# RWKV mixer: driving the value projection, the last key-tile work and the preparation of the first scan units from one loop

A Trainium2 kernel in Tile, reviewed for correctness before it was run.

## The reference

~~~python
import math
import jax
import jax.numpy as jnp
from jax import lax
import numpy as np
D_MODEL = 1024
BATCH = 1
SEQ = 1024
DEPTH = 2
CONV_WIDTH_MIX = D_MODEL // 2
CONV_GROUPS = 8
CONV_K = 3
DIFF_HEADS = 4
DIFF_HEAD_DIM = 64
DIFF_WIDTH = DIFF_HEADS * 2 * DIFF_HEAD_DIM
IN_WIDTH = 3 * CONV_WIDTH_MIX + 3 * DIFF_WIDTH
SPLITS = [CONV_WIDTH_MIX, 2 * CONV_WIDTH_MIX, 3 * CONV_WIDTH_MIX,
          3 * CONV_WIDTH_MIX + DIFF_WIDTH, 3 * CONV_WIDTH_MIX + 2 * DIFF_WIDTH]
Q_BLOCK = 128
ROPE_THETA = 10000.0
SUBLN_EPS = 1e-5
RWKV_HEAD = 64
RWKV_HEADS = D_MODEL // RWKV_HEAD
LORA_DECAY = 64
LORA_AAA = 64
LORA_MV = 32
LORA_GATE = 160
GN_EPS = 64e-5
D_FF = 2816
FFN_CONV_K = 3
DN_ALPHA = (2 * DEPTH) ** 0.25
DN_BETA = (8 * DEPTH) ** -0.25
LN_EPS = 1e-5
N_EVEN = (DEPTH + 1) // 2
N_ODD = DEPTH // 2
kernel_name = 'hybrid_shortconv_diffattn_rwkv7_deepnorm'
def layer_norm(x, g, b):
    xf = x.astype(jnp.float32)
    mu = jnp.mean(xf, -1, keepdims=True)
    var = jnp.mean(jnp.square(xf - mu), -1, keepdims=True)
    return ((xf - mu) * lax.rsqrt(var + LN_EPS) * g + b).astype(x.dtype)
def causal_dwconv(u, w):
    K, C = w.shape
    return lax.conv_general_dilated(
        u, w[:, None, :].astype(u.dtype), window_strides=(1,), padding=[(K - 1, 0)],
        dimension_numbers=('NWC', 'WIO', 'NWC'), feature_group_count=C)
def rope_tables(T, dim):
    inv = 1.0 / (ROPE_THETA ** (jnp.arange(0, dim, 2, dtype=jnp.float32) / dim))
    ang = jnp.arange(T, dtype=jnp.float32)[:, None] * inv[None, :]
    return jnp.cos(ang), jnp.sin(ang)
def apply_rope(x, cos, sin):
    c = cos[None, :, None, :]
    s = sin[None, :, None, :]
    x1, x2 = jnp.split(x, 2, axis=-1)
    return jnp.concatenate([x1 * c - x2 * s, x2 * c + x1 * s], axis=-1).astype(x.dtype)
def diff_attention(q, k, v, lam):
    T = q.shape[3]
    scale = DIFF_HEAD_DIM ** -0.5
    outs = []
    for i in range(T // Q_BLOCK):
        s0 = i * Q_BLOCK
        e = s0 + Q_BLOCK
        s = jnp.einsum('bhmqd,bhmkd->bhmqk', q[:, :, :, s0:e], k[:, :, :, :e],
                       preferred_element_type=jnp.float32) * scale
        mask = jnp.arange(e)[None, :] <= jnp.arange(s0, e)[:, None]
        p = jax.nn.softmax(jnp.where(mask, s, -jnp.inf), axis=-1)
        a = p[:, :, 0] - lam * p[:, :, 1]
        outs.append(jnp.einsum('bhqk,bhkd->bhqd', a.astype(v.dtype), v[:, :, :e]))
    return jnp.concatenate(outs, axis=2)
def even_mixer(x, w_in, conv_w, lam_q1, lam_k1, lam_q2, lam_k2, subln_g, w_out,
               lam_init, cos, sin):
    B, T, _ = x.shape
    h = x @ w_in
    gb, gc, xin, q, k, v = jnp.split(h, SPLITS, axis=-1)
    y_a = gb * causal_dwconv(gc * xin, conv_w)
    q = apply_rope(q.reshape(B, T, 2 * DIFF_HEADS, DIFF_HEAD_DIM), cos, sin)
    k = apply_rope(k.reshape(B, T, 2 * DIFF_HEADS, DIFF_HEAD_DIM), cos, sin)
    qh = q.reshape(B, T, DIFF_HEADS, 2, DIFF_HEAD_DIM).transpose(0, 2, 3, 1, 4)
    kh = k.reshape(B, T, DIFF_HEADS, 2, DIFF_HEAD_DIM).transpose(0, 2, 3, 1, 4)
    vh = v.reshape(B, T, DIFF_HEADS, 2 * DIFF_HEAD_DIM).transpose(0, 2, 1, 3)
    lam = (jnp.exp(jnp.sum(lam_q1.astype(jnp.float32) * lam_k1.astype(jnp.float32)))
           - jnp.exp(jnp.sum(lam_q2.astype(jnp.float32) * lam_k2.astype(jnp.float32)))
           + lam_init)
    o = diff_attention(qh, kh, vh, lam).astype(jnp.float32)
    o = o * lax.rsqrt(jnp.mean(jnp.square(o), -1, keepdims=True) + SUBLN_EPS) * subln_g
    o = o * (1.0 - lam_init)
    y_b = o.transpose(0, 2, 1, 3).reshape(B, T, DIFF_WIDTH).astype(x.dtype)
    return jnp.concatenate([y_a, y_b], axis=-1) @ w_out
def wkv7_scan(r, w, k, v, a, b):
    B, T, H, N = r.shape
    def step(S, inp):
        r_t, w_t, k_t, v_t, a_t, b_t = inp
        sa = jnp.einsum('bhvk,bhk->bhv', S, a_t)
        S = S * w_t[:, :, None, :] + sa[..., None] * b_t[:, :, None, :] + v_t[..., None] * k_t[:, :, None, :]
        return S, jnp.einsum('bhvk,bhk->bhv', S, r_t)
    xs = tuple(jnp.moveaxis(t.astype(jnp.float32), 1, 0) for t in (r, w, k, v, a, b))
    _, o = lax.scan(step, jnp.zeros((B, H, N, N), jnp.float32), xs)
    return jnp.moveaxis(o, 0, 1)
def rwkv7_time_mix(x, mix, w_r, w_k, w_v, w_o, w0, w1, w2, a0, a1, a2, g1, g2,
                   k_k, k_a, r_k, gn_g, gn_b, v_first, vres):
    B, T, C = x.shape
    H, N = RWKV_HEADS, RWKV_HEAD
    xx = jnp.pad(x, ((0, 0), (1, 0), (0, 0)))[:, :-1] - x
    xr, xw, xk, xv, xa, xg = [x + xx * mix[i] for i in range(6)]
    r = xr @ w_r
    k = xk @ w_k
    v = xv @ w_v
    w_log = -jax.nn.softplus(-(w0 + jnp.tanh(xw @ w1) @ w2)) - 0.5
    decay = jnp.exp(-jnp.exp(w_log.astype(jnp.float32)))
    if vres is None:
        v_first = v
    else:
        v0, v1, v2 = vres
        v = v + (v_first - v) * jax.nn.sigmoid(v0 + (xv @ v1) @ v2)
    a = jax.nn.sigmoid(a0 + (xa @ a1) @ a2)
    g = jax.nn.sigmoid(xg @ g1) @ g2
    kk = (k * k_k).astype(jnp.float32).reshape(B, T, H, N)
    kk = kk / jnp.maximum(jnp.sqrt(jnp.sum(jnp.square(kk), -1, keepdims=True)), 1e-12)
    k = k * (1 + (a - 1) * k_a)
    rh = r.reshape(B, T, H, N)
    kh = k.reshape(B, T, H, N)
    vh = v.reshape(B, T, H, N)
    ah = a.astype(jnp.float32).reshape(B, T, H, N)
    o = wkv7_scan(rh, decay.reshape(B, T, H, N), kh, vh, -kk, kk * ah)
    mu = jnp.mean(o, -1, keepdims=True)
    var = jnp.mean(jnp.square(o - mu), -1, keepdims=True)
    o = ((o - mu) * lax.rsqrt(var + GN_EPS)).reshape(B, T, C) * gn_g + gn_b
    bonus = jnp.sum((rh * kh * r_k).astype(jnp.float32), -1, keepdims=True) * vh.astype(jnp.float32)
    o = (o + bonus.reshape(B, T, C)).astype(x.dtype)
    return (o * g) @ w_o, v_first
def conv_glu_ffn(x, w_up, conv_w, conv_b, w_down):
    h = causal_dwconv(x @ w_up, conv_w) + conv_b
    gate, up = jnp.split(h, 2, axis=-1)
    return (jax.nn.silu(gate) * up) @ w_down
def setup_inputs(seed: int = 0) -> dict:
    key = jax.random.key(seed)
    ks = iter(jax.random.split(key, 48))
    f32 = jnp.float32
    D = D_MODEL
    def nrm(shape, scale):
        return jax.random.normal(next(ks), shape, f32) * scale
    def unif(shape, lo, hi):
        return jax.random.uniform(next(ks), shape, f32, lo, hi)
    x = nrm((BATCH, SEQ, D), 1.0)
    col_scale = jnp.concatenate([
        jnp.ones((2 * CONV_WIDTH_MIX,), f32), jnp.full((CONV_WIDTH_MIX,), DN_BETA, f32),
        jnp.ones((2 * DIFF_WIDTH,), f32), jnp.full((DIFF_WIDTH,), DN_BETA, f32)])
    ev_w_in = nrm((N_EVEN, D, IN_WIDTH), D ** -0.5) * col_scale
    ev_conv_w = nrm((N_EVEN, CONV_K, CONV_WIDTH_MIX), CONV_K ** -0.5)
    ev_lam_q1 = nrm((N_EVEN, DIFF_HEAD_DIM), 0.1)
    ev_lam_k1 = nrm((N_EVEN, DIFF_HEAD_DIM), 0.1)
    ev_lam_q2 = nrm((N_EVEN, DIFF_HEAD_DIM), 0.1)
    ev_lam_k2 = nrm((N_EVEN, DIFF_HEAD_DIM), 0.1)
    ev_subln_g = 1.0 + nrm((N_EVEN, 2 * DIFF_HEAD_DIM), 0.02)
    ev_w_out = nrm((N_EVEN, D, D), D ** -0.5 * DN_BETA)
    rw_mix = unif((N_ODD, 6, D), 0.0, 1.0)
    rw_w_r = nrm((N_ODD, D, D), D ** -0.5)
    rw_w_k = nrm((N_ODD, D, D), D ** -0.5)
    rw_w_v = nrm((N_ODD, D, D), D ** -0.5 * DN_BETA)
    rw_w_o = nrm((N_ODD, D, D), D ** -0.5 * DN_BETA)
    rw_w0 = unif((N_ODD, D), -5.0, 0.5)
    rw_w1 = nrm((N_ODD, D, LORA_DECAY), D ** -0.5)
    rw_w2 = nrm((N_ODD, LORA_DECAY, D), 0.1 * LORA_DECAY ** -0.5)
    rw_a0 = nrm((N_ODD, D), 0.1)
    rw_a1 = nrm((N_ODD, D, LORA_AAA), D ** -0.5)
    rw_a2 = nrm((N_ODD, LORA_AAA, D), 0.5 * LORA_AAA ** -0.5)
    rw_g1 = nrm((N_ODD, D, LORA_GATE), D ** -0.5)
    rw_g2 = nrm((N_ODD, LORA_GATE, D), LORA_GATE ** -0.5)
    rw_k_k = 0.85 + nrm((N_ODD, D), 0.02)
    rw_k_a = 1.0 + nrm((N_ODD, D), 0.02)
    rw_r_k = -0.04 + nrm((N_ODD, RWKV_HEADS, RWKV_HEAD), 0.02)
    rw_gn_g = 1.0 + nrm((N_ODD, D), 0.02)
    rw_gn_b = nrm((N_ODD, D), 0.02)
    rw_v0 = nrm((N_ODD - 1, D), 0.1)
    rw_v1 = nrm((N_ODD - 1, D, LORA_MV), D ** -0.5)
    rw_v2 = nrm((N_ODD - 1, LORA_MV, D), 0.5 * LORA_MV ** -0.5)
    ffn_w_up = nrm((DEPTH, D, 2 * D_FF), D ** -0.5 * DN_BETA)
    ffn_conv_w = nrm((DEPTH, FFN_CONV_K, 2 * D_FF), FFN_CONV_K ** -0.5)
    ffn_conv_b = nrm((DEPTH, 2 * D_FF), 0.02)
    ffn_w_down = nrm((DEPTH, D_FF, D), D_FF ** -0.5 * DN_BETA)
    ln1_g = 1.0 + nrm((DEPTH, D), 0.02)
    ln1_b = nrm((DEPTH, D), 0.02)
    ln2_g = 1.0 + nrm((DEPTH, D), 0.02)
    ln2_b = nrm((DEPTH, D), 0.02)
    return {
        'x': x,
        'ev_w_in': ev_w_in, 'ev_conv_w': ev_conv_w,
        'ev_lam_q1': ev_lam_q1, 'ev_lam_k1': ev_lam_k1, 'ev_lam_q2': ev_lam_q2, 'ev_lam_k2': ev_lam_k2,
        'ev_subln_g': ev_subln_g, 'ev_w_out': ev_w_out,
        'rw_mix': rw_mix, 'rw_w_r': rw_w_r, 'rw_w_k': rw_w_k, 'rw_w_v': rw_w_v, 'rw_w_o': rw_w_o,
        'rw_w0': rw_w0, 'rw_w1': rw_w1, 'rw_w2': rw_w2,
        'rw_a0': rw_a0, 'rw_a1': rw_a1, 'rw_a2': rw_a2,
        'rw_g1': rw_g1, 'rw_g2': rw_g2,
        'rw_k_k': rw_k_k, 'rw_k_a': rw_k_a, 'rw_r_k': rw_r_k,
        'rw_gn_g': rw_gn_g, 'rw_gn_b': rw_gn_b,
        'rw_v0': rw_v0, 'rw_v1': rw_v1, 'rw_v2': rw_v2,
        'ffn_w_up': ffn_w_up, 'ffn_conv_w': ffn_conv_w, 'ffn_conv_b': ffn_conv_b, 'ffn_w_down': ffn_w_down,
        'ln1_g': ln1_g, 'ln1_b': ln1_b, 'ln2_g': ln2_g, 'ln2_b': ln2_b,
    }
def reference(x, ev_w_in, ev_conv_w, ev_lam_q1, ev_lam_k1, ev_lam_q2, ev_lam_k2,
              ev_subln_g, ev_w_out,
              rw_mix, rw_w_r, rw_w_k, rw_w_v, rw_w_o, rw_w0, rw_w1, rw_w2,
              rw_a0, rw_a1, rw_a2, rw_g1, rw_g2, rw_k_k, rw_k_a, rw_r_k,
              rw_gn_g, rw_gn_b, rw_v0, rw_v1, rw_v2,
              ffn_w_up, ffn_conv_w, ffn_conv_b, ffn_w_down,
              ln1_g, ln1_b, ln2_g, ln2_b):
    T = x.shape[1]
    cos, sin = rope_tables(T, DIFF_HEAD_DIM)
    v_first = None
    for l in range(DEPTH):
        if l % 2 == 0:
            i = l // 2
            lam_init = 0.8 - 0.6 * math.exp(-0.3 * l)
            y = even_mixer(x, ev_w_in[i], ev_conv_w[i], ev_lam_q1[i], ev_lam_k1[i],
                           ev_lam_q2[i], ev_lam_k2[i], ev_subln_g[i], ev_w_out[i],
                           lam_init, cos, sin)
        else:
            j = l // 2
            vres = None if j == 0 else (rw_v0[j - 1], rw_v1[j - 1], rw_v2[j - 1])
            y, v_first = rwkv7_time_mix(
                x, rw_mix[j], rw_w_r[j], rw_w_k[j], rw_w_v[j], rw_w_o[j],
                rw_w0[j], rw_w1[j], rw_w2[j], rw_a0[j], rw_a1[j], rw_a2[j],
                rw_g1[j], rw_g2[j], rw_k_k[j], rw_k_a[j], rw_r_k[j],
                rw_gn_g[j], rw_gn_b[j], v_first, vres)
        x = layer_norm(DN_ALPHA * x + y, ln1_g[l], ln1_b[l])
        f = conv_glu_ffn(x, ffn_w_up[l], ffn_conv_w[l], ffn_conv_b[l], ffn_w_down[l])
        x = layer_norm(DN_ALPHA * x + f, ln2_g[l], ln2_b[l])
    return x
_drawn_inputs = setup_inputs
def setup_inputs(seed=0):
    import zlib
    import numpy as np
    out = dict(_drawn_inputs(seed))
    spreads = {}
    factors = {'ev_lam_q1': 8.0,
     'ev_lam_k1': 7.33,
     'ev_lam_q2': 8.0,
     'ev_lam_k2': 3.353,
     'ev_subln_g': 8.0,
     'rw_w1': 8.0,
     'rw_w2': 8.0,
     'rw_a0': 7.664,
     'rw_k_k': 21.447,
     'rw_k_a': 8.0,
     'rw_r_k': 8.0,
     'rw_gn_g': 25.444,
     'rw_gn_b': 26.005,
     'ffn_conv_b': 8.0}
    for name, (base, spread) in spreads.items():
        noise = np.random.default_rng([zlib.crc32(name.encode()), seed]).standard_normal(out[name].shape)
        drawn = base * np.exp(spread * noise) if base else spread * noise
        out[name] = jnp.asarray(drawn.astype(out[name].dtype))
    for name, factor in factors.items():
        out[name] = (out[name] * factor).astype(out[name].dtype)
    return out
~~~

## The kernel before

This version produced NaN or inf:

~~~text
NonfiniteError: aS1_8686 has 16384 nan elements, 50%
~~~

Parts that the change does not touch are left out, as marked.

~~~python
import itertools
import math
from contextlib import ExitStack
import numpy as np
import concourse.bass as bass
import concourse.tile as tile
from concourse import mybir
from concourse._compat import with_exitstack
F32 = mybir.dt.float32
F32R = mybir.dt.float32r
AF = mybir.ActivationFunctionType
ALU = mybir.AluOpType
AX = mybir.AxisListType
P = 128
T = 1024
D = 1024
KT = D // P
FF = 2816
NC = FF // P
ALPHA = 4.0 ** 0.25
LN_EPS = 1e-5
GN_EPS = 64e-5
SUB_EPS = 1e-5
LAM_INIT = 0.8 - 0.6 * math.exp(-0.0)
DECAY_C = math.exp(-0.5)
NEG = -1.0e30
AHEAD = 1500
LEAD = 2
FILL0 = (1, 1, 1, 1, 2, 2, 2, 2)
LOADS = (2, 0, 0, 6)
OPS = (1, 2, 2, 2, 0, 2, 2, 3)
# ... lines 32 to 43 left out
NPAR = _n
class Kern:
    def __init__(self, ctx, tc, ins, out):
# ... lines 47 to 50 left out
        self.pu = ctx.enter_context(tc.tile_pool(name="pu", bufs=40))
        self.pw = ctx.enter_context(tc.tile_pool(name="pw", bufs=6))
        self.pr = ctx.enter_context(tc.tile_pool(name="pr", bufs=2))
        self.ph = ctx.enter_context(tc.tile_pool(name="ph", bufs=2))
        self.ps = ctx.enter_context(tc.tile_pool(name="ps", bufs=4))
        self.pc = ctx.enter_context(tc.tile_pool(name="pc", bufs=1))
        self.pA = ctx.enter_context(tc.tile_pool(name="pA", bufs=2, space=bass.MemoryType.PSUM))
        self.pB = ctx.enter_context(tc.tile_pool(name="pB", bufs=4, space=bass.MemoryType.PSUM))
        self.pd = ctx.enter_context(tc.tile_pool(name="pd", bufs=1, space=bass.MemoryType.DRAM))
        self.par = self.pc.tile([P, NPAR], F32, name="par")
        self.ident = self.pc.tile([P, P], F32, name="ident")
        self.mhalf = self.pc.tile([P, 16], F32, name="mhalf")
# ... lines 63 to 66 left out
    def U(self, s="u", dt=F32, shape=(P, 1024)):
        return self.pu.tile(list(shape), dt, tag="u", name=self.nm(s))
    def W(self, s="w", dt=F32R):
        return self.pw.tile([P, 1024], dt, tag="w", name=self.nm(s))
    def RAW(self, s="raw"):
        return self.pr.tile([P, 1024], F32, tag="raw", name=self.nm(s))
    def H(self, s="h"):
        return self.ph.tile([P, 512], F32, tag="h", name=self.nm(s))
    def S(self, w, s="s", tag=None, bufs=None):
        kw = {"bufs": bufs} if bufs else {}
        return self.ps.tile([P, w], F32, tag=tag or f"s{w}", name=self.nm(s), **kw)
    def A(self, s="psA"):
        return self.pA.tile([P, 1024], F32, tag="A", name=self.nm(s))
    def B(self, s="psB"):
        return self.pB.tile([P, 512], F32, tag="B", name=self.nm(s))
# ... lines 82 to 223 left out
    def out_proj(self, w, yhl, resid, tail, in_w=(0, 1, 7), eng=None):
# ... lines 225 to 229 left out
        for t in range(8):
            for dh in range(2):
                ds_ = slice(dh * 512, dh * 512 + 512)
                ps = self.B("op")
                for kt in range(KT):
                    yh, yl = yhl(kt, t)
                    if dh == 0 and kt == 4:
                        r = self.U("res")
                        nc.sync.dma_start(r, resid[t])
# ... lines 239 to 243 left out
    def mixer0(self, then):
# ... lines 245 to 259 left out
        mneg = self.pc.tile([P, P], F32, tag="sq", name="mneg")
        ones = self.pc.tile([P, 1], F32, name="ones")
# ... lines 262 to 265 left out
        subg = self.pc.tile([P, 1], F32, name="subg")
        nc.gpsimd.tensor_scalar(subg, self.pc_("subg"), 1.0 - LAM_INIT, 0.0, ALU.mult, ALU.add)
        lam = self.pc.tile([P, 4], F32, name="lam")
# ... lines 269 to 281 left out
        yS = [self.pd.tile([P, T], F32, name=f"yS{i}") for i in range(KT - 1)]
# ... lines 283 to 347 left out
        def scores(hd, i):
            L = (i + 1) * P
# ... lines 350 to 372 left out
        def turn(hd, i, p):
            qp, sub = i // 2, i % 2
            ng = (2 * qp + 1) // 4 + 1
            if sub == 0:
                ats[hd, qp] = ([self.U("ath", F32R) for _ in range(ng)], [self.U("atl", F32R) for _ in range(ng)])
            at = ats[hd, qp]
            for g in range((i + 4) // 4):
                n = min(4, i + 1 - g * 4)
                ps = self.B("at")
                for j in range(n):
                    nc.tensor.transpose(ps[:, j * P:j * P + P], p[:, (g * 4 + j) * P:(g * 4 + j + 1) * P], self.ident)
                psv = ps.rearrange("p (j q) -> p j q", q=P)[:, :n, :]
                hv = at[0][g].rearrange("p (j q) -> p j q", q=256)[:, :n, sub * P:sub * P + P]
                lv = at[1][g].rearrange("p (j q) -> p j q", q=256)[:, :n, sub * P:sub * P + P]
                nc.scalar.copy(hv, psv)
                nc.vector.tensor_sub(lv, psv, hv.bitcast(F32))
        def values(hd, qp):
            at = ats[hd, qp]
            vh, vl = vt[hd]
            ps = self.B("oT")
            nj = 2 * qp + 2
            for j in range(nj):
                o = 0 if j < nj - 1 else P
                js = slice(j * P, j * P + P)
                g, b = j // 4, (j % 4) * 256
                self.mm3(ps[:, o:256], vh[:, js], vl[:, js], at[0][g][:, b + o:b + 256], at[1][g][:, b + o:b + 256], j == 0, j == nj - 1)
            if qp == 0:
                yb[hd] = self.U("ot")
# ... lines 401 to 507 left out
    def rwkv(self, xf, then):
# ... lines 509 to 512 left out
        der = pc.tile([P, 80], F32, name="der")
# ... lines 514 to 520 left out
        ind = pc.tile([P, 2], F32, name="ind")
        nc.sync.dma_start(ind, ins["ind"])
        blk = pc.tile([P, P], F32, tag="sq", name="blk")
        nc.sync.dma_start(blk, ins["blk"])
        msk = pc.tile([P, P], F32, name="msk")
        nc.sync.dma_start(msk, ins["msk"])
        gc = pc.tile([P, 2, 2, 2, 16], F32, name="gc")
        gateS = [pd.tile([4, P, T], F32, name=f"gateS{i}") for i in range(2)]
        rTS = [pd.tile([P, T], F32, name=f"rTS{i}") for i in range(8)]
        boS = [pd.tile([P, T], F32, name=f"boS{i}") for i in range(8)]
        xfS = [pd.tile([P, T], F32, name=f"xfS{i}") for i in range(8)]
        for kt in range(KT):
            nc.sync.dma_start(xfS[kt], xf[kt])
        bvS = [pd.tile([4, P, T], F32, name=f"bvS{i}") for i in range(2)]
        vS = [pd.tile([8, P, 512], F32, name=f"vS{i}") for i in range(2)]
        aS, rS = ([pd.tile([4, P, T], F32, name=f"{n}S{i}") for i in range(2)] for n in "ar")
        bkS = [pd.tile([4, P, 2 * T], F32, name=f"bkS{i}") for i in range(2)]
# ... lines 538 to 585 left out
        gfS = [pd.tile([P, T], F32, name=f"gfS{i}") for i in range(2)]
# ... lines 587 to 667 left out
        wks = []
        for ct, at in project(xs, ins["wr"], r_evac, True):
            if at != "t":
                drain(lo, 2)
            if (ct, at) == (5, "m"):
                drain(kops, 2)
            if at == "t" and ct >= LEAD:
                drain(kops, 1)
            if at == "t" and ct in (1, KT - 2):
                wks.append(load_w(ins["wk"], len(wks)))
        drain(lo)
# ... lines 679 to 719 left out
        nc.sync.dma_start(cmask, ins["cmask"].broadcast_to([P, T]))
        xv, wvs, parts = [[], []], [], {}
        ch = lambda ap: ap.rearrange("p (c s) -> p c s", s=64)
        ch2 = lambda ap: ap.rearrange("p (c a s) -> p c a s", a=2, s=64)
# ... lines 724 to 792 left out
        def k_pre(ct):
            psk = []
            parts[ct] = (psk, k_evac(ct, psk))
            drain(parts[ct][1], 1)
        def k_step(ct, psk):
            parts[ct][0].append(psk)
            drain(parts[ct][1], 1)
            if ct and ct != 6:
                drain(parts[ct - 1][1])
        vops = spread(xv, 3, xfS)
        for ct, at in project(xk, ins["wk"], k_step, ws=wks):
            if at == "m":
                k_pre(ct)
                if ct > 1:
                    drain(parts[ct - 1][1], 1)
            if at == "t":
                if ct == 0:
                    drain(parts[5][1], 1)
                if ct == 2:
                    drain(parts[5][1])
                if ct in (3, 5):
                    k_pre((ct + 9) // 2)
# ... lines 815 to 844 left out
        ST = pc.tile([P, 2, 256], F32, name="ST")
        nc.gpsimd.memset(ST, 0.0)
        YS = [[pd.tile([P, 1024], F32, name=f"YS{q}_{i}") for i in range(2)] for q in range(4)]
        mbc = [msk[:, j * 64:j * 64 + 64].rearrange("p (o b t) -> p o b t", o=1, b=1).broadcast_to([P, 2, 4, 64]) for j in range(2)]
        Z = [self.W("z", F32) for _ in range(2)]
# ... lines 850 to 865 left out
        def prepare1(q, g, u):
            XS = []
            tD = pd.tile([2, 32, 32, 32], F32, name=self.nm("tD"))
# ... lines 869 to 871 left out
                for i in range(2):
                    pv = chunk_products(bk, zv, i)
                    nc.vector.tensor_mul(xs[:, i * 512:i * 512 + 512].rearrange("p (h c t) -> p h c t", h=2, t=64), pv, mbc[0])
                    if i == 1:
                        xv = xs.rearrange("p (h t) -> p h t", t=64)
                        for b in range(2):
                            nc.sync.dma_start(tD[b, s * 16:s * 16 + 16].rearrange("h s t -> s h t"), xv[s * 64 + b * 32:s * 64 + b * 32 + 32, :, b * 32:b * 32 + 32])
                    yield
                XS.append(xs)
            u["XS"] = XS
            G = self.U("G")
            tDf = tD.rearrange("b h s t -> (b h) (s t)")
            nc.sync.dma_start(G[0:64, :], tDf)
            nc.sync.dma_start(G[64:128, :], tDf)
            yield
            R = self.W("R", F32)
            Gv = G.rearrange("p (s t) -> p s t", t=32)
            Rv = R[:, :512].rearrange("p (j t) -> p j t", t=32)
            for pa in range(2):
                nc.vector.tensor_copy(Rv[half(pa)], G[half(pa), :].rearrange("p (j a t) -> p j a t", a=2, t=32)[:, :, pa, :])
            for r in range(1, 31):
                nj, nt = (r + 1) // 2, 31 - r
                tv = R[:, 512:512 + nj * nt].rearrange("p (j t) -> p j t", t=nt)
                nc.vector.tensor_tensor(tv, Rv[:, :nj, r:r + 1].broadcast_to([P, nj, nt]),
                                        Gv[:, r:r + 1, r + 1:].broadcast_to([P, nj, nt]), op=ALU.mult)
                nc.vector.tensor_add(Rv[:, :nj, r + 1:], Rv[:, :nj, r + 1:], tv)
                if r in (8, 16):
                    yield
            for pa in range(2):
                nc.vector.memset(R[half(pa), :512][:, pa::34], 1.0)
            nc.vector.tensor_copy(G[:, :512].rearrange("p (t j) -> p t j", j=16), Rv.rearrange("p j t -> p t j"))
            tT = pd.tile([2, 32, 16, 2, 32], F32, name=self.nm("tT"))
            tU = pd.tile([32, 32, 32], F32, name=self.nm("tU"))
            for pa in range(2):
                nc.sync.dma_start(tT[:, :, :, pa, :].rearrange("b h j t -> (b h) j t"), Rv[half(pa)])
                nc.sync.dma_start(tU[:, :, pa * 16:pa * 16 + 16], G[pa * 64:pa * 64 + 32, :512].rearrange("p (t j) -> p t j", j=16))
            u["tT"], u["tU"] = tT, tU
            yield
        def prepare3(q, g, u):
            AR, BKT = [], []
            for s in range(2):
                ar, bt = self.U("ar"), self.U("bkt")
                bk, zv = chunk_operands(q, g, s, 1)
                for i in range(2):
                    pv = chunk_products(bk, zv, i)
                    ad = ar[:, i * 512:i * 512 + 512].rearrange("p (h c t) -> p h c t", h=2, t=64)
                    nc.scalar.copy(ad, pv)
                    nc.gpsimd.tensor_tensor(ad, ad, mbc[1], op=ALU.mult)
                    pt = self.B("bt")
                    for c in range(4):
                        nc.tensor.transpose(pt[:, c * P:c * P + P], bk[:, i * 512 + c * P:i * 512 + c * P + P], self.ident)
                    nc.scalar.copy(bt[:, i * 512:i * 512 + 512], pt)
                    yield
                AR.append(ar)
                BKT.append(bt)
            u["AR"], u["BKT"] = AR, BKT
        def prepare2(q, g, u):
            XS, tT, tU = u["XS"], u["tT"], u["tU"]
            TT = self.U("TT")
            tv = TT.rearrange("p (h t) -> p h t", t=64)
            for s in range(2):
                nc.gpsimd.memset(tv[64 * s + 32:64 * s + 64, :, 0:32], 0.0)
                for b in range(2):
                    nc.sync.dma_start(tv[64 * s + 32 * b:64 * s + 32 * b + 32, :, b * 32:b * 32 + 32],
                                      tT[b, s * 16:s * 16 + 16].rearrange("h j a t -> (j a) h t"))
                nc.sync.dma_start(XS[s].rearrange("p (h t) -> p h t", t=64)[s * 64:s * 64 + 32, :, 0:32],
                                  tU[s * 16:s * 16 + 16].rearrange("h t j -> t h j"))
            u["TT"] = TT
            yield
            pt = self.B("mg")
            pm = self.H("pm")
            lo = [slice(64 * s, 64 * s + 32) for s in range(2)]
            hi = [slice(64 * s + 32, 64 * s + 64) for s in range(2)]
            for h in range(16):
                for s in range(2):
                    a = XS[s][:, h * 64:h * 64 + 64]
                    nc.tensor.matmul(pt[hi[s], h * 32:h * 32 + 32], a[lo[s], 32:64], a[lo[s], 0:32], start=True, stop=True)
            for s in range(2):
                nc.vector.tensor_copy(pm[hi[s], :].rearrange("p (h j a) -> p h j a", a=2, j=16), pt[hi[s], :512].rearrange("p (h a j) -> p h j a", a=2, j=16))
            yield
            pt = self.B("mg")
            for h in range(16):
                for s in range(2):
                    nc.tensor.matmul(pt[lo[s], h * 32:h * 32 + 32], pm[hi[s], h * 32:h * 32 + 32], TT[hi[s], h * 64 + 32:h * 64 + 64], start=True, stop=True)
            for s in range(2):
                nc.scalar.copy(tv[lo[s], :, 32:64], pt[lo[s], :].rearrange("p (h t) -> p h t", t=32))
            yield
            XV = []
            RB = self.U("rb")
            for s in range(2):
                pairs = lambda S: S[g][2 * s:2 * s + 2, :, q * 256:q * 256 + 256].rearrange("i (h p) t -> p (i h) t", h=2)
                nc.sync.dma_start(XS[s][half(s), :].rearrange("p (n t) -> p n t", n=4), pairs(aS))
                xv = self.U("xv")
                nc.sync.dma_start(xv[half(1 - s), :].rearrange("p (c v) -> p c v", c=4),
                                  vS[g][2 * q:2 * q + 2, :, s * 256:s * 256 + 256].rearrange("t (a s) v -> s (t a) v", a=2))
                nc.sync.dma_start(RB[half(s), :].rearrange("p (n t) -> p n t", n=4), pairs(rS))
                XV.append(xv)
            u["XV"], u["RB"] = XV, RB
            yield
        hot = lambda: self.tc.high_priority(AHEAD)
        heads = [(n, s, half(s), ((n // 2) * 8 + (n % 2) * 4) * 64, (n // 2) * 512 + (n % 2) * 64) for n in range(4) for s in range(2)]
        def chunks(work, pump):
            ps_ = self.A("sq")
            po_ = self.B("po")
            at = []
            for w, (i, c) in enumerate(work):
                (q, g), u = units[i], U_[i]
                if c == 0:
                    u["O"] = self.U("O")
                    for s in range(2):
                        nc.scalar.copy(u["XV"][s][half(s), 0:256], ST[half(s), g, :])
                at.append((q, g, u, c, ps_[:, w * 512:w * 512 + 512], po_[:, w * 256:w * 256 + 256]))
            xss = []
            with hot():
                for q, g, u, c, ps, po in at:
                    for n, s, F, o, _ in heads:
                        nc.tensor.matmul(ps[F, n * 64:n * 64 + 64], u["XS"][s][:, o + c * 64:o + c * 64 + 64], u["XV"][s][:, c * 256 + n * 64:c * 256 + n * 64 + 64], start=True, stop=True)
                    xs = self.S(256, "xs")
                    nc.scalar.copy(xs, ps[:, 0:256])
                    xss.append(xs)
            for w, (q, g, u, c, ps, po) in enumerate(at):
                for n, s, F, _, _ in heads:
                    nc.tensor.matmul(po[F, n * 64:n * 64 + 64], u["RB"][F, n * 256 + c * 64:n * 256 + c * 64 + 64], u["XV"][s][F, c * 256 + n * 64:c * 256 + n * 64 + 64], start=w == 0 and n == 0, stop=False)
            pump()
            with hot():
                for (q, g, u, c, ps, po), xs in zip(at, xss):
                    for n, s, F, o, _ in heads:
                        nc.tensor.matmul(ps[F, 256 + n * 64:320 + n * 64], u["TT"][F, o + c * 64:o + c * 64 + 64], xs[F, n * 64:n * 64 + 64], start=True, stop=True)
                    for s in range(2):
                        nc.scalar.copy(u["XV"][s][half(s), c * 256:c * 256 + 256], ps[half(s), 256:512])
            pump()
            with hot():
                for q, g, u, c, ps, po in at:
                    if q == 3 and c == 3:
                        continue
                    for n, s, F, _, o in heads:
                        nc.tensor.matmul(ps[F, n * 64:n * 64 + 64], u["BKT"][s][:, o + c * P:o + c * P + 64], u["XV"][s][:, c * 256 + n * 64:c * 256 + n * 64 + 64], start=True, stop=True)
                    sm = self.S(256, "sm")
                    nc.vector.tensor_add(sm, ps[:, 0:256], ST[:, g, :])
                    gv = lambda F: gc[F, g, :, :, 4 * q + c:4 * q + c + 1].rearrange("p a h o -> p (a h) o").broadcast_to([F.stop - F.start, 4, 64])
                    v4 = lambda ap: ap.rearrange("p (n v) -> p n v", v=64)
                    if c < 3:
                        for s in range(2):
                            F = half(s)
                            nc.vector.tensor_tensor(v4(u["XV"][s][F, c * 256 + 256:c * 256 + 512]), v4(sm[F, :]), gv(F), op=ALU.mult)
                    eng = nc.gpsimd if c < 3 else nc.vector
                    eng.tensor_tensor(v4(ST[:, g, :]), v4(sm), gv(slice(0, P)), op=ALU.mult)
            pump()
            for w, (q, g, u, c, ps, po) in enumerate(at):
                for n, s, F, o, _ in heads:
                    nc.tensor.matmul(po[F, n * 64:n * 64 + 64], u["AR"][s][:, o + c * 64:o + c * 64 + 64], u["XV"][s][:, c * 256 + n * 64:c * 256 + n * 64 + 64], start=False, stop=w == len(at) - 1 and n == 3)
            for q, g, u, c, ps, po in at:
                nc.scalar.copy(u["O"][:, c * 256:c * 256 + 256], po)
            pump()
        def finish(q, g, O):
            Ov = O.rearrange("p (h v) -> p h v", v=64)
            mu = self.S(16, "gmu")
            nc.vector.tensor_reduce(mu, Ov, axis=AX.X, op=ALU.add)
            nc.vector.tensor_scalar(mu, mu, 1.0 / 64, None, ALU.mult)
            bc = lambda t: t.rearrange("p (h o) -> p h o", o=1).broadcast_to([P, 16, 64])
            nc.vector.tensor_tensor(Ov, Ov, bc(mu), op=ALU.subtract)
            yield
            Y = self.W("Y", F32)
            nc.scalar.activation(Y, O, AF.Square)
            vr = self.S(16, "gvr")
            nc.vector.tensor_reduce(vr, Y.rearrange("p (h v) -> p h v", v=64), axis=AX.X, op=ALU.add)
            nc.vector.tensor_scalar(vr, vr, 1.0 / 64, GN_EPS, ALU.mult, ALU.add)
            nc.gpsimd.tensor_tensor(vr, vr, self.mhalf, op=ALU.pow)
            nc.vector.tensor_tensor(Ov, Ov, bc(vr), op=ALU.mult)
            bv, gt = self.RAW("bv"), self.RAW("gt")
            for t, src in ((bv, bvS), (gt, gateS)):
                nc.gpsimd.dma_start(t.rearrange("p (i t) -> p i t", i=4), src[g][:, :, q * 256:q * 256 + 256].rearrange("i p t -> p i t"))
            yield
            for i in range(2):
                pt = self.B("yt")
                for c in range(4):
                    nc.tensor.transpose(pt[:, c * P:c * P + P], O[:, c * 256 + i * P:c * 256 + i * P + P], self.ident)
                for s in range(2):
                    pr = 2 * s + i
                    kt = 4 * g + pr
                    nc.scalar.activation(Y[:, pr * 256:pr * 256 + 256].rearrange("p (c t) -> p c t", t=64), pt.rearrange("p (c s t) -> p c s t", s=2, t=64)[:, :, s, :],
                                         AF.Identity, scale=self.pc_("gng", kt), bias=self.pc_("gnb", kt))
                yield
            eng = nc.vector if q == 3 else nc.gpsimd
            eng.tensor_tensor(Y, Y, bv, op=ALU.add)
            eng.tensor_tensor(Y, Y, gt, op=ALU.mult)
            nc.gpsimd.dma_start(YS[q][g], Y)
            yield
        units = [(q, g) for q in range(4) for g in range(2)]
        n_u = len(units)
        U_ = [{} for _ in range(n_u)]
        none = iter(())
        p1, p2, p3 = ((lambda i, f=f: f(*units[i], U_[i]) if i < n_u else none) for f in (prepare1, prepare2, prepare3))
        def chain(*gens):
            for gen in gens:
                yield from gen
        drain(vops)
        pre = chain(p1(0), p1(1), p3(0), p2(0), p1(2))
        vgen = project(xv, ins["wv"], v_evac, ws=wvs, pair=False)
        gen = gates()
        for ct in range(8):
            drain(vgen, 1)
            if ct in (5, 6):
                drain(gen, 1)
            drain(pre, 2)
            drain(vgen, 1)
            drain(pre, 2)
        drain(vgen)
        drain(pre)
        hl = {}
        def take(q, g):
            if (q, g) not in hl:
                hl[q, g] = self.load_split2(YS[q][g], self.U, "yh")
            return hl[q, g]
        def get(kt, t):
            h, l = take(t // 2, kt // 4)
            o = (kt % 4) * 256 + (t % 2) * P
            return h[:, o:o + P], l[:, o:o + P]
        after = then(get)
        tail = none
        steps = {(6, 1): 1, (6, 3): 1, (6, 5): 1, (6, 9): 2, (7, 0): 1, (7, 1): 1, (7, 2): 1}
        steps.update({(7, p): 1 for p in range(6, 10)})
        steps.update({(8, p): 1 + p % 2 for p in range(10)})
        early = {(7, 4): 0, (8, 0): 1, (8, 5): 2}
        for i in range(n_u + 1):
            g1, g2, g3, tl = p1(i + 3), p2(i + 1), p3(i + 1), tail
            count = [0]
            def pump():
                p = count[0]
                count[0] += 1
                if p in (0, 2, 3, 4):
                    drain(g2, 1)
                if p in (5, 6, 7, 8):
                    drain(g3, 1)
                drain(g1, 1)
                drain(gen, 1)
                if p in (0, 2, 4, 5, 7):
                    drain(tl, 1)
                if (i, p) in early:
                    take(early[i, p], 0)
                    take(early[i, p], 1)
                drain(after, steps.get((i, p), 0))
            for h in range(2):
                chunks(([(i - 1, 2 + h)] if i else []) + ([(i, h)] if i < n_u else []), pump)
            drain(tl)
            drain(g2)
            drain(g3)
            drain(g1)
            tail = finish(*units[i - 1], U_[i - 1]["O"]) if i else none
        for _ in range(5):
            drain(tail, 1)
            drain(after, 1)
        drain(tail)
        drain(after)
def build(tc, ins, out, stop=None):
    with ExitStack() as ctx:
        k = Kern(ctx, tc, ins, out)
        nc = k.nc
        def res_tail(alpha, tail):
            def f(t, r, dh, ps):
                ds_ = slice(dh * 512, dh * 512 + 512)
                nc.vector.scalar_tensor_tensor(r[:, ds_], r[:, ds_], alpha, ps, ALU.mult, ALU.add)
                if dh == 1:
                    tail(t, r)
            return f
        r0 = {}
        x = ins["x"]
        def first_out(get):
            tail, res = k.make_tail("l0g", "l0b", (ins["lng"][0:1, :], ins["lnb"][0:1, :]), "hl")
            yield from k.out_proj(ins["wout"], get, [x[t * P:t * P + P, :] for t in range(8)], res_tail(ALPHA, tail))
            r0.update(res)
        k.mixer0(first_out)
        if stop == "m0":
            for t in range(8):
                nc.sync.dma_start(out[t * P:t * P + P, :], r0["acc"][t])
            return
        if stop == "f0":
            tail, r1 = k.make_tail("l1g", "l1b", (ins["lng"][1:2, :], ins["lnb"][1:2, :]), "out")
            k.ffn(0, r0["xs"], r0["acc"], tail)
            return
        tail, r1 = k.make_tail("l1g", "l1b", (ins["lng"][1:2, :], ins["lnb"][1:2, :]), "f32")
        r1["spill"] = [k.pd.tile([P, D], F32, name=f"resS{t}") for t in range(8)]
        k.ffn(0, r0["xs"], r0["acc"], tail)
        r2 = {}
        def mix_out(get):
            tail, res = k.make_tail("l2g", "l2b", (ins["lng"][2:3, :], ins["lnb"][2:3, :]), "hl")
            yield from k.out_proj(ins["wo"], get, r1["spill"], res_tail(1.0, tail), in_w=(3, 4), eng=nc.vector)
            r2.update(res)
        k.rwkv(r1["xf"], mix_out)
        if stop == "m1":
            for t in range(8):
                nc.sync.dma_start(out[t * P:t * P + P, :], r2["acc"][t])
            return
        tail, _ = k.make_tail(None, None, (ins["lng"][3:4, :], ins["lnb"][3:4, :]), "out")
        k.ffn(1, r2["xs"], r2["acc"], tail)
def pack(inputs):
    f = {n: np.asarray(v) for n, v in inputs.items()}
    o = {}
    x = f["x"][0]
    o["x"] = np.ascontiguousarray(x)
    o["xT"] = np.ascontiguousarray(x.T).reshape(KT, P, T)
    def cols(w):
        n = w.shape[1] // P
        return np.ascontiguousarray(w.reshape(KT, P, n, P).transpose(2, 1, 0, 3)).reshape(n, P, KT * P)
    o["win"] = cols(f["ev_w_in"][0])
    o["wout"] = np.ascontiguousarray(f["ev_w_out"][0]).reshape(KT, P, D)
    o["wup"] = np.stack([cols(f["ffn_w_up"][l]) for l in range(2)])
    o["wdn"] = np.ascontiguousarray(f["ffn_w_down"]).reshape(2, NC, P, D)
    for n, s in (("wr", "rw_w_r"), ("wk", "rw_w_k"), ("wv", "rw_w_v")):
        o[n] = cols(f[s][0])
    o["wo"] = np.ascontiguousarray(f["rw_w_o"][0]).reshape(KT, P, D)
    def lo1(w, reps):
        w = np.concatenate([w] * reps, axis=1)
        w = np.concatenate([w, w[:, :P - w.shape[1]]], axis=1) if w.shape[1] < P else w
        return np.ascontiguousarray(w.reshape(KT, P, P).transpose(1, 0, 2)).reshape(P, KT * P)
    g1, g2 = f["rw_g1"][0], f["rw_g2"][0]
    o["lo1"] = np.stack([lo1(f["rw_w1"][0], 2), lo1(f["rw_a1"][0], 2), lo1(g1[:, :P], 1), lo1(g1[:, P:], 4)])
    o["lo2"] = np.stack([np.concatenate([f["rw_w2"][0]] * 2), np.concatenate([f["rw_a2"][0]] * 2), g2[:P],
                         np.concatenate([g2[P:]] * 4)])
    par = np.zeros((P, NPAR), np.float32)
    def put(name, a):
        a = np.asarray(a).reshape(-1, P).T
        c, w = _cols[name]
        assert a.shape[1] == w, (name, a.shape)
        par[:, c:c + w] = a
    put("conv", f["ev_conv_w"][0])
    put("subg", f["ev_subln_g"][0])
    for l in range(2):
        put(f"f{l}w", f["ffn_conv_w"][l])
        put(f"f{l}b", f["ffn_conv_b"][l])
    put("mix", f["rw_mix"][0])
    for n, s in (("w0", "rw_w0"), ("a0", "rw_a0"), ("kk", "rw_k_k"), ("ka", "rw_k_a"), ("rk", "rw_r_k"),
                 ("gng", "rw_gn_g"), ("gnb", "rw_gn_b")):
        put(n, f[s][0])
    lng = np.stack([f["ln1_g"][0], f["ln2_g"][0], f["ln1_g"][1], f["ln2_g"][1]])
    lnb = np.stack([f["ln1_b"][0], f["ln2_b"][0], f["ln1_b"][1], f["ln2_b"][1]])
    o["lng"], o["lnb"] = lng, lnb
    for i in range(3):
        put(f"l{i}g", lng[i])
        put(f"l{i}b", lnb[i])
    o["par"] = par
    o["lam"] = np.stack([f["ev_lam_q1"][0], f["ev_lam_k1"][0], f["ev_lam_q2"][0], f["ev_lam_k2"][0]])[None]
    o["ident"] = np.eye(P, dtype=np.float32)
    pw = (10000.0 ** (np.arange(0, 64, 2) / 64.0)).astype(np.float32)
    inv = np.float32(1.0) / pw
    ang = (np.arange(T, dtype=np.float32)[:, None] * inv[None, :]).astype(np.float64)
    c, s = np.cos(ang).astype(np.float32).T, np.sin(ang).astype(np.float32).T
    o["cosT"] = np.ascontiguousarray(np.concatenate([c, c, c, c]))
    o["sinT"] = np.ascontiguousarray(np.concatenate([-s, s, -s, s]))
    i = np.arange(P)
    o["mneg"] = np.where(i[None, :] <= i[:, None], 0.0, NEG).astype(np.float32)
    o["ind"] = (i[:, None] // 64 == np.arange(2)[None, :]).astype(np.float32)
    o["blk"] = (i[:, None] // 64 == i[None, :] // 64).astype(np.float32)
    s_, t_ = i[:, None] % 64, i[None, :] % 64
    o["msk"] = np.where(i[None, :] < 64, s_ < t_, s_ <= t_).astype(np.float32)
    o["cmask"] = (np.arange(T)[None, :] % 64 != 0).astype(np.float32)
    return {n: np.ascontiguousarray(v) for n, v in o.items()}
def kernel(**inputs):
    import concourse.bacc as bacc
    from concourse.bass_utils import run_bass_kernel_spmd
    arrays = pack(inputs)
    nc = bacc.Bacc("TRN2", target_bir_lowering=False, num_devices=1)
    ins = {n: nc.dram_tensor(n, a.shape, mybir.dt.from_np(a.dtype), kind="ExternalInput").ap() for n, a in arrays.items()}
    out = nc.dram_tensor("out", (T, D), F32, kind="ExternalOutput").ap()
    with tile.TileContext(nc, schedule_with_timeline_sim=True) as tc:
        build(tc, ins, out)
    r = run_bass_kernel_spmd(nc, [arrays], core_ids=[0])
    return r.results[0]["out"].reshape(1, T, D)
~~~

## The change

The value projection is walked directly with `for ct, at in vgen`, so that other work can be attached to named points of it. The evacuation generators of key tiles 6 and 7 are advanced one step each at the middles of value tiles 0 and 1, so their vector work and stores run under value matmuls. The preparation chain for the first scan units still advances two steps per yield, and the gate generator still advances at tiles 5 and 6. Every `aS` and `bkS` row should then be stored before the scan preparation loads it.

~~~diff
--- before.py
+++ after.py
@@ -1068,16 +1068,15 @@
         drain(vops)
         pre = chain(p1(0), p1(1), p3(0), p2(0), p1(2))
         vgen = project(xv, ins["wv"], v_evac, ws=wvs, pair=False)
         gen = gates()
-        for ct in range(8):
-            drain(vgen, 1)
-            if ct in (5, 6):
+        for ct, at in vgen:
+            if at == "m" and ct < 2:
+                for j in (6, 7):
+                    drain(parts[j][1], 1)
+            if at == "m" and ct in (5, 6):
                 drain(gen, 1)
             drain(pre, 2)
-            drain(vgen, 1)
-            drain(pre, 2)
-        drain(vgen)
         drain(pre)
         hl = {}
         def take(q, g):
             if (q, g) not in hl:
~~~

## The check

The check is the build for the chip, then a run in the instruction-level simulator with its race detector on. The run must end, and the outputs must be finite and agree with the reference within bounds. The ways it can end:

A. it passes
B. a data race: two accesses to the same memory (SBUF, PSUM or DRAM) that nothing orders, a PSUM bank conflict among them
C. a semaphore race: a wait that different increments can meet, or an increment or clear that is not ordered with a wait and can change what the wait sees
D. deadlock or hang: instructions wait on each other for ever, whether the build finds the cycle, the simulator stops, or the run times out
E. NaN or inf turns up in an output or on the way
F. wrong values: finite, but they differ from the reference by more than the check allows
G. a read of memory that was never written or still holds another tile's data, or an access out of bounds
H. the build refuses the kernel: no space, an operand or instruction that the hardware rules do not allow, or a check of the builder such as low-precision accumulation
I. the chip stops the program with an error

## The review, before the run

**What the old failure says.** `aS1` holds channel tiles 4 to 7. A report of 16384 NaN elements at 50% means a load of 32768 elements, which fits 2 tiles × 64 partitions × 256 tokens. `chunk_operands` is not shown, but one head half of `aS[1][2:4]` has that shape. Exactly one of tiles 6 and 7 was therefore missing.

The key loop says which one. `k_step(7)` reaches `if ct and ct != 6: drain(parts[ct - 1][1])`, which exhausts `parts[6]`. `parts[7]` gets one step from `k_pre(7)` at "t" 5 and one from `k_step(7)`. No visible line of the old version advances it further.

**Does the new loop supply enough steps?** `parts[7]` gets step 3 at (0, "m") and step 4 at (1, "m"). In steady state a key tile gets one step in `k_pre`, one in its own `k_step`, one at the next "m", and the rest in the next `k_step`. Tile 5 is treated alike: one step at "t" 0 and the rest at "t" 2.

This pattern fits four steps, but the body of `k_evac` is not shown and there is no closing `drain(parts[7][1])`. If a fifth step issued a store, NaN would come back. This place deserves the least trust.

**Order against the readers.** `prepare1` yields 4 + 1 + 2 + 1 = 8 times. The chain `p1(0), p1(1), p3(0), p2(0), p1(2)` has 8 + 8 + 4 + 4 + 8 = 32 yields, and 16 projection yields times `drain(pre, 2)` make 32.

- `p1(0)` reads only group 0, that is tiles 0 to 3.
- `p1(1)` starts at chain step 9, on the fifth projection yield, (2, "m"). Its `s = 1` load of tiles 6 and 7 comes at step 11, on the sixth.
- Both added drains are traced by the third yield, so store precedes load in program order. The DRAM tiles come from `pd`, so that dependency is tracked.
- `p2(0)` reads `vS[0]` at chain step 24, on the twelfth yield, after tiles 0 to 3 are evacuated. This is unchanged.

**Yield shape.** The old loop took two steps per tile, and the other callers unpack `(ct, at)`. With `pair=False`, two yields per tile with "m" first match the old placement of `drain(gen, 1)` at tiles 5 and 6. The `for` exhausts `vgen`, so dropping `drain(vgen)` is safe.

**Exhausted generators.** `drain(parts[6][1], 1)` is a no-op here. The code already drains finished generators, for example `tail` and `none`, so no exception is expected.

**PSUM.** Tag "A" has two slots, held by key tiles 6 and 7 after the paired tail. Value tile 0 can take the slot of tile 6, whose reader is already drained. Value tile 1 may wait for tile 7's slot, but its release depends only on `parts[7]`, which needs no value result. No cycle is visible.

**SBUF slots.** Tag "u" has 40 slots. Around value tiles 0 and 1 the live set is 16 split operands in `xv`, a few `parts[7]` tiles (about ten at a guess), and the first `xs`, `G` and value temporaries. That is roughly 35. The later peak, with three units of `XS` plus `AR`, `BKT`, `TT` and `RB`, is as before, and that version got through the build.

Tag "w" has 6 slots: two `Z`, value weights, `bk` and `R`. The weights free up from value matmuls; those of value tile 1 may wait for `parts[7]`, which needs no value result.

**Other consumers of tile 7.** `gc` and, probably, `boS[7]` are also filled by the key evacuation. Their readers are `chunks` and `v_evac(6)`, both later than (1, "m").

**Main scan loop.** Unchanged. `chunks` has four `pump()` calls, so eight per unit. The `steps` entries for p = 8 and 9 never fire, which only delays the output projection; the final drains cover the rest.

**Numerics.** No arithmetic is rewritten; the further steps of `parts[7]`, which no visible line advanced before, are now traced.

Chances: A 0.74, B 0.03, C 0.01, D 0.06, E 0.08, F 0.04, G 0.02, H 0.02, I 0.00.

Forecast: A

## The result

The version passed the check.

## Why

**The missing steps of key tile 7.** In the earlier version, the visible lines advance `parts[7]` twice: once from `k_pre((ct + 9) // 2)` at "t" 5, and once from `drain(parts[ct][1], 1)` in `k_step(7)`. No later key tile calls `drain(parts[ct - 1][1])` for it. `parts[6]` is exhausted by `k_step(7)`, because the guard `if ct and ct != 6` lets ct = 7 through.

That run stopped with `aS1_8686 has 16384 nan elements, 50%`. The simulator fills unwritten memory with NaN. Half of a two-tile read being NaN fits a read of tiles 6 and 7 with only tile 6 stored.

**Why two more steps are enough.** The new loop runs `drain(parts[j][1], 1)` for j = 6 and 7 at "m" of value tiles 0 and 1, so `parts[7]` reaches four steps. An ordinary middle key tile gets one step in `k_pre`, one in its `k_step`, one at the next "m", and the rest in the next `k_step`. The passing run shows that no store the scan needs was left behind. One drain fewer, such as `ct < 1`, might leave a store untraced and the same NaN (not run).

**Why the steps come early enough.** `prepare1` yields eight times. In `chain(p1(0), p1(1), p3(0), p2(0), p1(2))` unit 1 therefore starts at chain step 9, and its `s = 1` operands are requested at step 11. With `drain(pre, 2)` per projection yield, step 11 falls on the sixth yield.

The two drains come on yields 1 and 2, ahead of `drain(pre, 2)` in the loop body. The DRAM stores are therefore traced before the loads, and the dependency tracker makes the loads wait. Traced after the load, a store could not feed it. The load would read unwritten bytes, as before; drains moved to tiles 3 and 4 could do this (not run).

**Nothing else moved.** The old loop took two projection steps per tile with two chain steps after each, so 16 yields gave 32 chain steps. That is 8 + 8 + 4 + 4 + 8, the whole chain. The new `for ct, at in vgen` gives the same 32 if there are 16 yields. `drain(gen, 1)` keeps its place after the first yield of tiles 5 and 6 if that yield is "m". The `for` exhausts `vgen`, so the removed `drain(vgen)` has nothing left to do.

**Finished generators and slots.** `parts[6]` is already exhausted, so its two drains do nothing. The code elsewhere drains exhausted generators too, such as `none`. The body of the added steps is not printed, but the visible call `k_evac(ct, psk)` names no value result. The check confirms that the build found places for all tiles and that no wait was circular.

**What the evidence does not settle.** The bodies of `k_evac`, `project`, `chunk_operands` and `v_evac` are not printed. It is not shown which step of `parts[7]` stores `aS[1]`, whether a fifth step exists, or whether `bkS[1]` was also short before. The diff changes only this loop and the earlier run failed on this tensor, so the two runs support the account but do not prove each step.

## On a chip

The pass shows values and ordering in the simulator only; no chip run is shown. The spilled rows go out to DRAM and come back by DMA, and the Trainium skill, page "DMA: Bandwidth & Descriptors", says that sharing a queue does not order two DMAs and that only the full completion count does, so on a chip the order rests on the generated waits. Speed, and whether the added work really runs under the value matmuls, are also open.

## The review in hindsight

The forecast was right. Two counts decided it: `parts[7]` rises from two steps to four, the pattern that serves other key tiles, and the added drains fall on yields 1 and 2 while the load of tiles 6 and 7 falls on yield 6. It also rightly put the least trust in the unprinted length of `k_evac`, since no closing `drain(parts[7][1])` is visible.

One statement was firmer than its ground. "Exactly one of tiles 6 and 7 was therefore missing" rests on an assumed load shape of 32768 elements inside `chunk_operands`, which is not printed. The one printed `aS` load, `pairs(aS)` in `prepare2`, covers 65536 elements, so that load was not the one reported. The conclusion still agrees with the step count of the key loop, which was the stronger argument. The slot total of "roughly 35" was likewise an estimate.

## What to carry to other kernels

When work is split into generators and each is finished by its successor, check the last one, because no successor finishes it. Count the steps each generator receives against those a middle one gets, and find the step at which the first reader of its output is traced. A NaN share in the failing tensor, such as 50%, can be compared with the load's shape to narrow down which piece was never stored. If the fix relies on a fixed number of steps, a closing drain before the first reader removes the dependence on that number.
